# A change to a kernel

A Trainium2 kernel in Tile. Each change is traced through the code before it is run; then its result is given, and at the end why.

## The inputs

From the reference program:

~~~python
D_MODEL = 1024
BATCH = 1
SEQ = 1024
DEPTH = 2
N_META = 16
N_MIXERS = 2
N_A_LAYERS = (DEPTH + 1) // 2
N_B_LAYERS = DEPTH // 2
SC_WIDTH = 3
D_RNN = 1280
RG_BLOCKS = 10
RG_BLOCK_DIM = D_RNN // RG_BLOCKS
RG_CONV_WIDTH = 4
RG_C = 8.0
D_FF = 2816
FFN_CONV_WIDTH = 3
RMS_EPS = 1e-6
kernel_name = "hybrid_shortconv_rglru_convffn"
_first_inputs = setup_inputs
_narrow_inputs = setup_inputs
~~~

The reference program's inputs, by name, type and shape:

~~~text
x: float32 [1, 1024, 1024]
meta_tokens: float32 [16, 1024]
norm_mix_g: float32 [2, 1024]
norm_ffn_g: float32 [2, 1024]
final_norm_g: float32 [1024]
sc_w_in: float32 [1, 1024, 3072]
sc_conv_w: float32 [1, 3, 1024]
sc_w_out: float32 [1, 1024, 1024]
rg_w_in: float32 [1, 1024, 2560]
rg_conv_w: float32 [1, 4, 1280]
rg_conv_b: float32 [1, 1280]
rg_w_gate_a: float32 [1, 10, 128, 128]
rg_b_gate_a: float32 [1, 1280]
rg_w_gate_x: float32 [1, 10, 128, 128]
rg_b_gate_x: float32 [1, 1280]
rg_lambda: float32 [1, 1280]
rg_w_out: float32 [1, 1280, 1024]
ffn_w_up: float32 [2, 1024, 5632]
ffn_conv_w: float32 [2, 3, 5632]
ffn_w_down: float32 [2, 2816, 1024]
~~~

## The kernel

This version passes the check below.

~~~python
from contextlib import ExitStack
import concourse.bass as bass
import concourse.tile as tile
from concourse import mybir
from concourse._compat import with_exitstack
FP32 = mybir.dt.float32
F32R = mybir.dt.float32r
AF = mybir.ActivationFunctionType
ALU = mybir.AluOpType
ENG = mybir.EngineType
P = 128
D = 1024
KD = D // P
N_META = 16
SEQ = 1024
T = SEQ + N_META
D_RNN = 1280
NR = D_RNN // P
D_FF = 2816
NF = D_FF // P
EPS = 1e-6
ALL = (0, 260)
TAIL = (8, 258)
OUT = (N_META, 256)
ORDER = (1, 2, 6, 5, 7, 4, 3)
NJ = KD // 2
SC_GROUPS = (4, 4)
RG_GROUPS = (6, 4)
FF_GROUPS = ((9, 9, 4), (9, 10, 3))
LAST = ("ffn_w_down", 1, 2)
PIECE = 4
def sc_units():
    out = []
    for i in range(0, KD, 2):
        out += [("cv", i, KD + i, 2 * KD + i), ("cv", i + 1, KD + i + 1, 2 * KD + i + 1), ("b", i, i, i + 1)]
    return out
def rg_units():
    return [("rg", i, NR + i, i) for i in range(NR)]
def ff_units():
    return [("ff", i, i, NF + i) for i in range(NF)]
def unit_block(name, layer, m0, m1):
    tiles = []
    for odd, m in ((1, m0), (1, m1), (0, m1), (0, m0)):
        tiles += [(2 * j + odd, m) for j in range(NJ)]
    return (name, layer, tiles)
def unit_order(u0, n):
    out = [(u0, 1)]
    for u in range(u0, n):
        out += [(u, p) for p in (2, 6, 5, 7)]
        if u < n - 1:
            out.append((u + 1, 1))
        out += [(u, p) for p in (4, 3)]
    return out
def down_block(name, layer, groups, g):
    k0, n = sum(groups[:g]), groups[g]
    ks = range(k0, k0 + n)
    if (name, layer, g) == LAST:
        return (name, layer, [(k, m) for m in range(KD) for k in ks])
    return (name, layer, [(k, m + i) for m in range(0, KD, 2) for k in ks for i in range(2)])
def stages():
    return [
        ("sc_w_in", 0, sc_units(), "sc_w_out", SC_GROUPS),
        ("ffn_w_up", 0, ff_units(), "ffn_w_down", FF_GROUPS[0]),
        ("rg_w_in", 0, rg_units(), "rg_w_out", RG_GROUPS),
        ("ffn_w_up", 1, ff_units(), "ffn_w_down", FF_GROUPS[1]),
    ]
def plan():
    out = []
    for name, layer, units, down, groups in stages():
        out += [unit_block(name, layer, m0, m1) for _, _, m0, m1 in units]
        if name == "rg_w_in":
            out += [("gates", i, [None, None]) for i in range(NR)]
        for g in range(len(groups)):
            out.append(down_block(down, layer, groups, g))
    return out
def block_cols(b):
    return len(b[2]) * P
SMALL = {}
def _lay_out_small():
    at = 0
    for name, n in (
        ("g_mix0", KD), ("g_ffn0", KD), ("g_mix1", KD), ("g_ffn1", KD), ("g_fin", KD),
        ("sc_conv", 3 * KD), ("ff_conv0", 6 * NF), ("ff_conv1", 6 * NF), ("rg_conv", 4 * NR),
        ("rg_conv_b", NR), ("b_a", NR), ("b_x", NR), ("lam", NR),
    ):
        SMALL[name] = (at, n)
        at += n
    return at
N_SMALL = _lay_out_small()
@with_exitstack
def trunk_kernel(ctx: ExitStack, tc: tile.TileContext, xt: bass.AP, small: bass.AP, ws: bass.AP, out: bass.AP):
    nc = tc.nc
    keep = ctx.enter_context(tc.tile_pool(name="keep", bufs=1))
    wpool = ctx.enter_context(tc.tile_pool(name="wpool", bufs=2))
    xpool = ctx.enter_context(tc.tile_pool(name="xpool", bufs=28))
    rpool = ctx.enter_context(tc.tile_pool(name="rpool", bufs=9))
    dram = ctx.enter_context(tc.tile_pool(name="dram", bufs=1, space=bass.MemoryType.DRAM))
    psum = ctx.enter_context(tc.tile_pool(name="psum", bufs=4, space=bass.MemoryType.PSUM))
    ctx.enter_context(tc.manual_schedule(engines={ENG.PE}))
    def banks():
        return psum.tile([P, 2, 512], FP32, tag="ps", name="ps")
    def row(name, dtype=FP32):
        return rpool.tile([P, T], dtype, tag="row", name=name, padded_shape=[P, T + 4])
    def wide_row(name):
        return rpool.tile([P, T + 4], FP32, tag="row", name=name)
    def half(t, off, tok, s):
        a, n = tok
        return t[:, off + a:off + a + 4 * n].rearrange("p (b s n) -> p b s n", b=2, s=2)[:, :, s, :]
    def flat(t, n):
        return t[:, :2 * n].rearrange("p (b n) -> p b n", b=2)
    cv = keep.tile([P, N_SMALL], FP32, name="cv")
    nc.scalar.dma_start(cv, small)
    def col(name, i):
        at, n = SMALL[name]
        return cv[:, at + i:at + i + 1]
    ones = keep.tile([P, P], F32R, name="ones")
    nc.gpsimd.memset(ones.bitcast(FP32), 1.0 / D)
    eps = keep.tile([P, 1], FP32, name="eps")
    nc.gpsimd.memset(eps, EPS)
    rn = keep.tile([P, T], FP32, name="rn")
    sp8 = keep.tile([P, NR], FP32, name="sp8")
    nsp8 = keep.tile([P, NR], FP32, name="nsp8")
    def softplus_lam():
        with tc.tile_pool(name="lamp", bufs=1) as lp:
            at, n = SMALL["lam"]
            lam = cv[:, at:at + n]
            z = lp.tile([P, NR], FP32, name="z")
            w = lp.tile([P, NR], FP32, name="w")
            w2 = lp.tile([P, NR], FP32, name="w2")
            acc = lp.tile([P, NR], FP32, name="lacc")
            nc.vector.scalar_tensor_tensor(z, lam, -1.0, lam, op0=ALU.mult, op1=ALU.max)
            nc.scalar.activation(z, z, AF.Exp, scale=-1.0)
            nc.vector.tensor_scalar_add(w, z, 2.0)
            nc.vector.reciprocal(w, w)
            nc.vector.tensor_mul(w, w, z)
            nc.vector.tensor_mul(w2, w, w)
            nc.vector.tensor_scalar(acc, w2, 2.0 / 17.0, 2.0 / 15.0, op0=ALU.mult, op1=ALU.add)
            for d in (13.0, 11.0, 9.0, 7.0, 5.0, 3.0, 1.0):
                nc.vector.tensor_mul(acc, acc, w2)
                nc.vector.tensor_scalar_add(acc, acc, 2.0 / d)
            nc.vector.tensor_mul(acc, acc, w)
            nc.vector.tensor_scalar(w2, lam, -1.0, 0.0, op0=ALU.mult, op1=ALU.max)
            nc.vector.tensor_add(acc, acc, w2)
            nc.vector.tensor_scalar_mul(sp8, acc, 8.0)
            nc.vector.tensor_scalar_mul(nsp8, acc, -8.0)
    blocks = plan()
    offsets = [0]
    for b in blocks:
        offsets.append(offsets[-1] + P * block_cols(b))
    index = {}
    for q, b in enumerate(blocks):
        index.setdefault((b[0], b[1]), []).append(q)
    def block(q):
        return ws[offsets[q]:offsets[q + 1]].rearrange("(p n) -> p n", p=P)
    C = NJ * P
    def fetch(q, at, n):
        raw = wpool.tile([P, C], FP32, tag="wraw", name="wraw", bufs=5)
        nc.sync.dma_start(raw[:, :n], block(q)[:, at:at + n])
        return raw
    def split_weights(src, n):
        hi = wpool.tile([P, C], F32R, tag="whi", name="whi", bufs=6)
        lo = wpool.tile([P, C], F32R, tag="wlo", name="wlo", bufs=6)
        nc.scalar.copy(hi[:, :n], src)
        nc.vector.tensor_sub(lo[:, :n], src, hi[:, :n].bitcast(FP32))
        return hi, lo
    def staging(tag):
        return wpool.tile([P, T], FP32, tag=tag, name=tag, bufs=1)
    def plain_piece(q, at, n):
        state = {}
        def load():
            state["raw"] = fetch(q, at, n)
        return load, lambda: split_weights(state["raw"][:, :n], n)
    def raw_piece(q, at, n):
        state = {}
        def load():
            state["raw"] = wpool.tile([P, n], FP32, tag="wgate", name="wgate", bufs=2)
            nc.sync.dma_start(state["raw"], block(q)[:, at:at + n])
        return load, lambda: state["raw"]
    def unit_pieces(q):
        st = {}
        def load(p):
            if p == 1:
                st[11] = fetch(q, 3 * C, C)
                st["s13"] = staging("s13")
                nc.sync.dma_start(st["s13"][:, :2 * C], block(q)[:, 2 * C:4 * C])
                nc.gpsimd.dma_start(st["s13"][:, :2 * C], block(q)[:, C:3 * C], accum_op=ALU.add)
            elif p == 2:
                st[12] = fetch(q, 0, C)
            elif p == 4:
                st[22] = fetch(q, C, C)
        def make(p):
            if p == 6:
                s24 = st["s24"] = staging("s24")
                nc.vector.tensor_add(s24[:, :C], st["s13"][:, :C], st[11])
                nc.vector.tensor_add(s24[:, C:2 * C], s24[:, :C], st[12])
            src = {
                1: lambda: st[11], 2: lambda: st[12], 4: lambda: st[22],
                5: lambda: st["s13"][:, :C], 7: lambda: st["s13"][:, C:2 * C],
                6: lambda: st["s24"][:, :C], 3: lambda: st["s24"][:, C:2 * C],
            }[p]()
            return split_weights(src, C)
        return {p: (lambda p=p: load(p), lambda p=p: make(p)) for p in ORDER}
    program = []
    def step(pieces, fn):
        program.append((pieces, fn))
    def hook(fn):
        program.append((None, fn))
    def run():
        pieces = []
        for ps, _ in program:
            pieces += [p for p in ps or () if p not in pieces]
        made, state = {}, {"loaded": 0, "made": 0}
        def ahead(i, last):
            while state["loaded"] < min(max(i + 9, last + 1), len(pieces)):
                pieces[state["loaded"]][0]()
                state["loaded"] += 1
            while state["made"] < min(max(i + 6, last + 1), len(pieces)):
                p = pieces[state["made"]]
                made[p] = p[1]()
                state["made"] += 1
        for ps, fn in program:
            if ps is None:
                fn()
                continue
            if ps:
                at = [pieces.index(p) for p in ps]
                ahead(min(at), max(at))
            fn(*[made[p] for p in ps])
    def square(h, m, tok, engine, sq=None):
        a, e = tok[0], tok[0] + 4 * tok[1]
        if m == 0:
            nc.scalar.activation(rn[:, a:e], h[:, a:e], AF.Square)
            return
        sq = row("sq") if sq is None else sq
        nc.scalar.activation(sq[:, a:e], h[:, a:e], AF.Square)
        engine.tensor_add(rn[:, a:e], rn[:, a:e], sq[:, a:e])
    def temp(dtype=FP32):
        return wpool.tile([P, 2 * ALL[1]], dtype, tag="tt", name="tt", bufs=3)
    def add_norm(tok, after=None):
        a0, n = tok
        for b in range(2):
            parts = {}
            a = a0 + 2 * n * b
            def first(a=a, parts=parts):
                ah, al = temp(F32R), temp(F32R)
                nc.scalar.copy(ah[:, :2 * n], rn[:, a:a + 2 * n])
                nc.vector.tensor_sub(al[:, :2 * n], rn[:, a:a + 2 * n], ah[:, :2 * n].bitcast(FP32))
                parts["x"] = ah, al
            def second(a=a, parts=parts):
                ps = banks()
                for s in range(2):
                    for q, x in enumerate(parts["x"]):
                        nc.tensor.matmul(ps[:, s, :n], lhsT=ones, rhs=x[:, s * n:(s + 1) * n], start=(q == 0), stop=(q == 1))
                r = rn[:, a:a + 2 * n]
                nc.scalar.activation(r.rearrange("p (s n) -> p s n", s=2), ps[:, :, :n], AF.Sqrt, bias=eps)
                nc.vector.reciprocal(r, r)
                if after is not None:
                    after(a, a + 2 * n)
            hook(first)
            step((), second)
    X = {}
    def split_x(src, n):
        t = xpool.tile([P, 4 * ALL[1]], F32R, tag="x", name="x")
        hi, lo = t[:, :2 * n], t[:, 2 * ALL[1]:2 * ALL[1] + 2 * n]
        nc.scalar.copy(flat(hi, n), src)
        nc.vector.tensor_sub(flat(lo, n), src, flat(hi, n).bitcast(FP32))
        return hi, lo
    def quarters(h0, h1, tok):
        return [half(h, 0, tok, s) for h in (h0, h1) for s in range(2)]
    def plain_operands(j, h0, h1, tok, gain):
        a, n = tok
        for m, h in ((2 * j, h0), (2 * j + 1, h1)):
            nc.scalar.activation(h[:, a:a + 4 * n], h[:, a:a + 4 * n], AF.Copy, scale=col(gain, m))
        for p, b in zip((1, "12", 2, 3), quarters(h0, h1, tok)):
            X[p, j] = split_x(b, n)
    def sum_operands(j, h0, h1, tok):
        n = tok[1]
        b11, b12, b21, b22 = quarters(h0, h1, tok)
        t1, t2 = flat(temp(), n), flat(temp(), n)
        nc.vector.tensor_sub(t1, b11, b12)
        nc.vector.scalar_tensor_tensor(t2, t1, -1.0, b22, op0=ALU.mult, op1=ALU.subtract)
        X[6, j] = split_x(t2, n)
        X[5, j] = split_x(t1, n)
        t3 = flat(temp(), n)
        nc.vector.tensor_sub(t3, b22, b12)
        X[7, j] = split_x(t3, n)
        t4 = flat(temp(), n)
        nc.vector.scalar_tensor_tensor(t4, t2, -1.0, b21, op0=ALU.mult, op1=ALU.subtract)
        X[4, j] = split_x(t4, n)
    def up(name, layer, units, tok, n_plain, new_out, finish, between=lambda u: None, in_last=()):
        a, n = tok
        bank, outs = {}, {}
        qs = index[name, layer]
        def plain_unit(u, jobs, w):
            (a12l, a22l, a21l, a11l) = w
            rows_of = ((a11l, a12l), (a21l, a22l))
            for m, b, j in jobs:
                if j == 0:
                    bank[u, m, b] = banks()
                ps = bank[u, m, b]
                c, t = slice(j * P, (j + 1) * P), slice(b * n, (b + 1) * n)
                for s in range(2):
                    k = 0
                    for odd, (hi, lo) in enumerate(rows_of[m]):
                        xh, xl = X[((1, "12"), (2, 3))[odd][s], j]
                        for wt, x in ((hi, xh), (hi, xl), (lo, xh)):
                            nc.tensor.matmul(
                                ps[:, s, :n], lhsT=wt[:, c], rhs=x[:, t],
                                start=(j == 0 and k == 0), stop=(j == NJ - 1 and k == 5),
                            )
                            k += 1
                if j == NJ - 1:
                    with tc.high_priority():
                        if u not in outs:
                            outs[u] = [new_out(u, 0), new_out(u, 1)]
                        to, off = outs[u][m]
                        to = to[:, off + a + 2 * b * n:off + a + 2 * (b + 1) * n].rearrange("p (s n) -> p s n", s=2)
                        nc.scalar.activation(to, ps[:, :, :n], AF.Copy, scale=(1.0, -1.0)[m])
                        del bank[u, m, b]
        def product(u, p, w):
            which = {1: "a", 6: "a", 7: "a", 4: "a", 2: "b", 5: "c", 3: "c"}[p]
            first, last = p in (1, 2, 5), p in (4, 2, 3)
            if first:
                bank[u, which] = banks()
            ps = bank[u, which]
            hi, lo = w
            for j in range(NJ):
                c = slice(j * P, (j + 1) * P)
                xh, xl = X[p, j]
                for b in range(2):
                    t = slice(b * n, (b + 1) * n)
                    for r, (wt, x) in enumerate(((hi, xh), (hi, xl), (lo, xh))):
                        nc.tensor.matmul(
                            ps[:, b, :n], lhsT=wt[:, c], rhs=x[:, t],
                            start=(first and j == 0 and r == 0), stop=(last and j == NJ - 1 and r == 2),
                            skip_group_check=True,
                        )
            with tc.high_priority():
                take(u, p)
        def take(u, p):
            def quarter(m, s):
                t, off = outs[u][m]
                return half(t, off, tok, s)
            ga, gb, gc = (bank[u, k][:, :, :n] if (u, k) in bank else None for k in "abc")
            if p == 1:
                outs[u] = [new_out(u, 0)]
                nc.scalar.copy(quarter(0, 0), ga)
            elif p == 2:
                nc.vector.tensor_add(quarter(0, 0), gb, quarter(0, 0))
            elif p == 6:
                nc.scalar.copy(quarter(0, 1), ga)
            elif p == 7:
                outs[u].append(new_out(u, 1))
                nc.scalar.copy(quarter(1, 1), ga)
                nc.vector.tensor_add(quarter(1, 1), gc, quarter(1, 1))
            elif p == 4:
                nc.scalar.copy(quarter(1, 0), ga)
            elif p == 3:
                nc.vector.tensor_add(quarter(0, 1), gc, quarter(0, 1))
        def finish_unit(u):
            for k in "abc":
                bank.pop((u, k), None)
            finish(u, *(t for t, _ in outs.pop(u)))
        spots = [(m, b) for m in range(2) for b in range(2)]
        for u in range(n_plain):
            pieces = tuple(plain_piece(qs[u], c * C, C) for c in range(4))
            if u == 0:
                jobs = [(m, b, j) for j in range(NJ) for m, b in spots]
            else:
                jobs = [(m, b, j) for m, b in spots for j in range(NJ)]
            step(pieces, lambda *w, u=u, jobs=jobs: plain_unit(u, jobs, w))
        yield
        for u in range(n_plain):
            between(u)
            hook(lambda u=u: finish_unit(u))
        pieces = {u: unit_pieces(qs[u]) for u in range(n_plain, len(units))}
        calls = list(in_last)
        for u, p in unit_order(n_plain, len(units)):
            step((pieces[u][p],), lambda w, u=u, p=p: product(u, p, w))
            if u == len(units) - 1 and calls:
                hook(calls.pop(0))
            if p == 3:
                between(u)
                hook(lambda u=u: finish_unit(u))
        for c in calls:
            hook(c)
    def down(name, layer, groups, zd, tok, residual, ready, at=lambda g, m: None):
        a, n = tok
        e = a + 4 * n
        z, h = {}, {}
        starts = [sum(groups[:g]) for g in range(len(groups) + 1)]
        def bring(k):
            s = staging(("s13", "s24")[k % 2])
            nc.gpsimd.dma_start(s[:, a:e], zd[k][:, a:e])
            hi = xpool.tile([P, 4 * ALL[1]], F32R, tag="x", name="zh")
            lo = xpool.tile([P, 4 * ALL[1]], F32R, tag="x", name="zl")
            nc.scalar.copy(hi[:, a:e], s[:, a:e])
            nc.vector.tensor_sub(lo[:, a:e], s[:, a:e], hi[:, a:e].bitcast(FP32))
            z[k] = hi, lo
        def bring_some(ks):
            return lambda: [bring(k) for k in ks]
        def get_rows(ms):
            for m in ms:
                h[m] = row("h")
                nc.sync.dma_start(h[m][:, a:e], residual(m)[:, a:e])
        def products(ps, w, g, c):
            t = slice(a + c * n, a + (c + 1) * n)
            for i, (hi, lo, at_) in enumerate(w):
                zh, zl = z[starts[g] + i]
                k = slice(at_ * P, (at_ + 1) * P)
                for r, (wt, x) in enumerate(((hi, zh), (hi, zl), (lo, zh))):
                    nc.tensor.matmul(ps, lhsT=wt[:, k], rhs=x[:, t], start=(i == 0 and r == 0), stop=(i == len(w) - 1 and r == 2))
        ps_of = {}
        def pair(g, m, c, w):
            k1 = groups[g]
            for i in range(c, min(c + 2, k1)):
                zh, zl = z[starts[g] + i]
                for r in range(2):
                    k = slice((2 * (i - c) + r) * P, (2 * (i - c) + r + 1) * P)
                    for b in range(2):
                        if i == 0:
                            ps_of[r, b] = banks()
                        ps = ps_of[r, b]
                        for s in range(2):
                            t = slice(a + (2 * b + s) * n, a + (2 * b + s + 1) * n)
                            for q, (wt, x) in enumerate(((0, zh), (0, zl), (1, zh))):
                                nc.tensor.matmul(
                                    ps[:, s, :n], lhsT=w[wt][:, k], rhs=x[:, t],
                                    start=(i == 0 and q == 0), stop=(i == k1 - 1 and q == 2),
                                )
                        if i == k1 - 1:
                            t = h[m + r][:, a + 2 * b * n:a + 2 * (b + 1) * n].rearrange("p (s n) -> p s n", s=2)
                            with tc.high_priority():
                                nc.vector.tensor_add(t, ps[:, :, :n], t)
                    if i == k1 - 1 and g == len(groups) - 1:
                        ready(m + r, h)
        def last_in_chunks(g, *parts):
            k = groups[g]
            w = [(hi, lo, c) for hi, lo in parts for c in range(PIECE)]
            end = None
            for c in range(4):
                t = slice(a + c * n, a + (c + 1) * n)
                for m in range(KD):
                    if m == 4 and c:
                        end()
                    ps = banks()
                    products(ps[:, 0, :n], w[m * k:(m + 1) * k], g, c)
                    with tc.high_priority():
                        nc.vector.tensor_add(h[m][:, t], ps[:, 0, :n], h[m][:, t])
                    end = ready(m, h, c, t) or end
            end()
        def steps():
            hook(lambda: get_rows(range(2)))
            for g, k in enumerate(groups):
                q = index[name, layer][g]
                if (name, layer, g) == LAST:
                    step(tuple(plain_piece(q, c * C, C) for c in range(k * KD // PIECE)), lambda *w, g=g: last_in_chunks(g, *w))
                    break
                new = list(range(starts[g + 1], starts[g + 2])) if g + 1 < len(groups) else []
                for m in range(0, KD, 2):
                    if g == 0 and m + 2 < KD:
                        hook(lambda m=m: get_rows([m + 2, m + 3]))
                    if m == 2:
                        hook(bring_some(new[:14 - k]))
                        new = new[14 - k:]
                    for c in range(0, k, 2):
                        w = min(2, k - c) * 2 * P
                        step((plain_piece(q, (m * k + 2 * c) * P, w),), lambda w, g=g, m=m, c=c: pair(g, m, c, w))
                        if m == KD - 2:
                            hook(bring_some(new[:2]))
                            new = new[2:]
                    if m == KD - 2:
                        hook(bring_some(new))
                    at(g, m)
        first = list(range(groups[0]))
        return steps, [bring_some(first[i:i + 2]) for i in range(0, len(first), 2)]
    def conv(t, cin, off, wname, at, taps, a, e):
        for k in range(taps - 2, -1, -1):
            s = off - (taps - 1) + k
            nc.vector.scalar_tensor_tensor(
                t[:, a:e], cin[:, a + s:e + s], col(wname, at + k), t[:, a:e], op0=ALU.mult, op1=ALU.add
            )
    def spilled(name, n):
        return [dram.tile([P, T], FP32, name=f"{name}{i}") for i in range(n)]
    def next_operands(hd, tok, gain):
        a, e = tok[0], tok[0] + 4 * tok[1]
        def ready(m, h):
            nc.sync.dma_start(hd[m][:, a:e], h[m][:, a:e])
            square(h[m], m, tok, nc.vector if m >= KD - 2 else nc.gpsimd)
            j = m // 2
            if m % 2:
                plain_operands(j, h[m - 1], h[m], tok, gain)
            if m in (1, 3):
                sum_operands(j, h[m - 1], h[m], tok)
            if m == KD - 1:
                for j in (NJ - 2, NJ - 1):
                    sum_operands(j, h[2 * j], h[2 * j + 1], tok)
        return ready
    rn2 = {}
    def first_operands():
        h = {}
        for m in range(KD):
            h[m] = row("h")
            nc.sync.dma_start(h[m], xt[:, m, :])
            square(h[m], m, ALL, nc.vector, staging(("s13", "s24")[m % 2]))
            if m % 2:
                plain_operands(m // 2, h[m - 1], h[m], ALL, "g_mix0")
        for j in range(NJ):
            sum_operands(j, h[2 * j], h[2 * j + 1], ALL)
    def sc_out(u, m):
        if sc_units()[u][0] == "b" or m == 0:
            return row("c"), 0
        t = wide_row("cin")
        nc.gpsimd.memset(t[:, :2], 0.0)
        return t, 2
    zd0 = spilled("zsc", KD)
    us = {}
    def sc_finish(u, t0, t1):
        kind, i = sc_units()[u][:2]
        if kind == "cv":
            c, cin = t0, t1[:, 2:T + 2]
            nc.vector.scalar_tensor_tensor(cin, c, -1.0, cin, op0=ALU.mult, op1=ALU.mult)
            nc.vector.tensor_mul(cin, cin, rn2[0])
            nc.scalar.activation(c, cin, AF.Copy, scale=col("sc_conv", 3 * i + 2))
            conv(c, t1, 2, "sc_conv", 3 * i, 3, 0, T)
            nc.vector.tensor_mul(c, c, rn)
            us[i] = c
            return
        for k, (t, sign) in enumerate(((t0, 1.0), (t1, -1.0))):
            nc.vector.scalar_tensor_tensor(t, t, sign, us.pop(i + k), op0=ALU.mult, op1=ALU.mult)
            nc.sync.dma_start(zd0[i + k], t)
    def square_rn(a, e):
        if not rn2:
            rn2[0] = row("rn2")
        nc.vector.tensor_mul(rn2[0][:, a:e], rn[:, a:e], rn[:, a:e])
    hd = [spilled(f"h{i}_", KD) for i in range(3)]
    def mixer_then(up_args, norm, down_args, extra=None, at=None):
        steps, brings = down(*down_args, **({"at": at} if at else {}))
        gen = up(*up_args, **dict(extra or {}, in_last=brings))
        next(gen)
        add_norm(*norm)
        for _ in gen:
            pass
        steps()
    hook(first_operands)
    mixer_then(
        ("sc_w_in", 0, sc_units(), ALL, 2, sc_out, sc_finish), (ALL, square_rn),
        ("sc_w_out", 0, SC_GROUPS, zd0, ALL, lambda m: xt[:, m, :], next_operands(hd[0], ALL, "g_ffn0")),
    )
    def ffn(layer, tok, otok, src, ready):
        zd = spilled(f"zff{layer}_", NF)
        wconv = f"ff_conv{layer}"
        a, e = tok[0], T
        oa = otok[0]
        def new_out(u, m):
            t = wide_row("cin")
            if a == 0:
                nc.gpsimd.memset(t[:, :2], 0.0)
            return t, 2
        def finish(u, g, v):
            ts = []
            for part, (cin, sign) in enumerate(((g, 1.0), (v, -1.0))):
                c = cin[:, a + 2:e + 2]
                nc.vector.scalar_tensor_tensor(c, c, sign, rn[:, a:e], op0=ALU.mult, op1=ALU.mult)
                at = 3 * (part * NF + u)
                t = row("t")
                nc.scalar.activation(t[:, oa:], cin[:, oa + 2:e + 2], AF.Copy, scale=col(wconv, at + 2))
                conv(t, cin, 2, wconv, at, 3, oa, e)
                if part == 0:
                    nc.scalar.activation(t[:, oa:], t[:, oa:], AF.Silu)
                ts.append(t)
            tg, tv = ts
            nc.vector.tensor_mul(tv[:, oa:], tv[:, oa:], tg[:, oa:])
            nc.sync.dma_start(zd[u][:, oa:], tv[:, oa:])
        mixer_then(
            ("ffn_w_up", layer, ff_units(), tok, 1, new_out, finish), (tok,),
            ("ffn_w_down", layer, FF_GROUPS[layer], zd, otok, lambda m: src[m], ready),
        )
    hook(softplus_lam)
    ffn(0, ALL, ALL, hd[0], next_operands(hd[1], ALL, "g_mix1"))
    zd1 = spilled("zrg", NR)
    rg = {}
    gate_pieces = [raw_piece(q, 0, 2 * P) for layer in range(NR) for q in index["gates", layer]]
    def rg_out(u, m):
        if m:
            return row("g"), 0
        t = wide_row("cin")
        nc.gpsimd.memset(t[:, :3], 0.0)
        return t, 3
    def rg_finish(i, cin, g):
        r = cin[:, 3:T + 3]
        nc.vector.tensor_mul(r, r, rn)
        u = row("u")
        nc.scalar.activation(u, r, AF.Identity, scale=col("rg_conv", 4 * i + 3), bias=col("rg_conv_b", i))
        conv(u, cin, 3, "rg_conv", 4 * i, 4, 0, T)
        nc.vector.scalar_tensor_tensor(g, g, -1.0, rn, op0=ALU.mult, op1=ALU.mult)
        rg[i] = u, g
    def gates(i, w):
        u, g = rg.pop(i)
        n = ALL[1]
        ra, ix, th = row("ra"), row("ix"), row("th")
        for q, (bias, got) in enumerate((("b_a", ra), ("b_x", ix))):
            c = slice(q * P, (q + 1) * P)
            for b in range(2):
                ps = banks()
                for s in range(2):
                    t = slice((2 * b + s) * n, (2 * b + s + 1) * n)
                    nc.tensor.matmul(ps[:, s, :n], lhsT=w[:, c], rhs=u[:, t], start=True, stop=True)
                t = got[:, 2 * b * n:2 * (b + 1) * n].rearrange("p (s n) -> p s n", s=2)
                with tc.high_priority():
                    nc.scalar.activation(t, ps[:, :, :n], AF.Sigmoid, bias=col(bias, i))
        nc.gpsimd.tensor_mul(ix, ix, u)
        nc.scalar.activation(th, ra, AF.Tanh, scale=sp8[:, i:i + 1])
        nc.scalar.activation(ra, ra, AF.Exp, scale=nsp8[:, i:i + 1])
        nc.scalar.activation(u, ra, AF.Square)
        nc.vector.scalar_tensor_tensor(th, u, 1.0, th, op0=ALU.add, op1=ALU.mult)
        nc.scalar.activation(th, th, AF.Sqrt)
        a = TAIL[0]
        nc.scalar.activation(g[:, a:], g[:, a:], AF.Gelu_apprx_tanh)
        nc.vector.tensor_mul(ix, ix, th)
        nc.vector.tensor_tensor_scan(th, ra, ix, 0.0, op0=ALU.mult, op1=ALU.add)
        nc.vector.tensor_mul(g[:, a:], th[:, a:], g[:, a:])
        nc.sync.dma_start(zd1[i][:, a:], g[:, a:])
    def add_gates(i):
        step((gate_pieces[i],), lambda w: gates(i, w))
    mixer_then(
        ("rg_w_in", 0, rg_units(), ALL, 1, rg_out, rg_finish), (ALL,),
        ("rg_w_out", 0, RG_GROUPS, zd1, TAIL, lambda m: hd[1][m], next_operands(hd[2], TAIL, "g_ffn1")),
        extra={"between": lambda u: add_gates(u - 1) if u else None},
        at=lambda g, m: add_gates(NR - 1) if (g, m) == (0, 0) else None,
    )
    def give_out(m, h, t):
        nc.vector.scalar_tensor_tensor(h[m][:, t], h[m][:, t], col("g_fin", m), rn[:, t], op0=ALU.mult, op1=ALU.mult)
        nc.sync.dma_start(out[:, m, t.start - N_META:t.stop - N_META], h[m][:, t])
    def last_ready(m, h, c, t):
        n = t.stop - t.start
        if m == 0:
            nc.scalar.activation(rn[:, t], h[m][:, t], AF.Square)
        else:
            sq = wpool.tile([P, 2 * ALL[1]], FP32, tag="tt", name="sq", bufs=3)
            nc.scalar.activation(sq[:, :n], h[m][:, t], AF.Square)
            (nc.vector if c == 3 else nc.gpsimd).tensor_add(rn[:, t], rn[:, t], sq[:, :n])
        if m < KD - 1:
            return None
        def end():
            ps = banks()
            nc.tensor.matmul(ps[:, 0, :n], lhsT=ones.bitcast(FP32), rhs=rn[:, t], start=True, stop=True)
            nc.scalar.activation(rn[:, t], ps[:, 0, :n], AF.Sqrt, bias=eps)
            nc.vector.reciprocal(rn[:, t], rn[:, t])
            for m in range(KD):
                give_out(m, h, t)
        return end
    ffn(1, TAIL, OUT, hd[2], last_ready)
    run()
def _by_channel(v):
    import numpy as _np
    v = _np.asarray(v)
    rows = v.reshape(-1, v.shape[-1] // P, P)
    return rows.transpose(2, 1, 0).reshape(P, -1)
def _block(inputs, b):
    import numpy as _np
    if b[0] == "gates":
        both = [inputs["rg_w_gate_a"][0, b[1]], inputs["rg_w_gate_x"][0, b[1]]]
        return _np.concatenate(both, axis=1)
    name, layer, tiles = b
    w = inputs[name][layer]
    return _np.concatenate([w[k * P:(k + 1) * P, m * P:(m + 1) * P] for k, m in tiles], axis=1)
def kernel(**inputs):
    import numpy as _np
    import concourse.bacc as _bacc
    from concourse.bass_utils import run_bass_kernel_spmd as _run
    inputs = {k: _np.asarray(v) for k, v in inputs.items()}
    tokens = _np.concatenate([inputs["meta_tokens"], inputs["x"][0]], axis=0)
    xt = _np.ascontiguousarray(tokens.T.reshape(KD, P, T).transpose(1, 0, 2))
    parts = {
        "g_mix0": inputs["norm_mix_g"][0], "g_ffn0": inputs["norm_ffn_g"][0],
        "g_mix1": inputs["norm_mix_g"][1], "g_ffn1": inputs["norm_ffn_g"][1],
        "g_fin": inputs["final_norm_g"], "sc_conv": inputs["sc_conv_w"][0],
        "ff_conv0": inputs["ffn_conv_w"][0], "ff_conv1": inputs["ffn_conv_w"][1],
        "rg_conv": inputs["rg_conv_w"][0], "rg_conv_b": inputs["rg_conv_b"][0],
        "b_a": inputs["rg_b_gate_a"][0], "b_x": inputs["rg_b_gate_x"][0], "lam": inputs["rg_lambda"][0],
    }
    small = _np.ascontiguousarray(_np.concatenate([_by_channel(parts[n]) for n in SMALL], axis=1))
    ws = _np.concatenate([_block(inputs, b).reshape(-1) for b in plan()])
    arrays = {"in_xt": xt, "in_small": small, "in_ws": ws}
    nc = _bacc.Bacc("TRN2", target_bir_lowering=False, num_devices=1)
    args = [nc.dram_tensor(n, a.shape, mybir.dt.from_np(a.dtype), kind="ExternalInput").ap() for n, a in arrays.items()]
    args.append(nc.dram_tensor("out_0", (P, KD, SEQ), FP32, kind="ExternalOutput").ap())
    with tile.TileContext(nc) as tc:
        trunk_kernel(tc, *args)
    r = _run(nc, [arrays], core_ids=[0])
    got = r.results[0]["out_0"]
    return _np.ascontiguousarray(got.transpose(2, 1, 0).reshape(1, SEQ, D))
~~~

## The check

Each version is built for the chip and then run in the instruction-level simulator with its race detector on. The run must end, and the outputs must be finite and agree with the reference within bounds. A version can fail by a data race, a semaphore race, a deadlock, NaN or inf, wrong values, a read of memory that it has not written, or a refusal by the build. The simulator fills memory that was never written with NaN and refuses most reads of bytes that still belong to an earlier tile. Tile gives a tile its slot at its first write; tiles of one tag take their slots in the order in which the code first writes them, while other ready work may be reordered; a deadlock over slots is found when the kernel is built.

## Change 1, to the kernel above

~~~diff
--- before.py
+++ after.py
@@ -27,6 +27,7 @@
 SC_GROUPS = (4, 4)
 RG_GROUPS = (6, 4)
 FF_GROUPS = ((9, 9, 4), (9, 10, 3))
+PLAIN = {("sc_w_in", 0): 2, ("ffn_w_up", 0): 1, ("rg_w_in", 0): 1, ("ffn_w_up", 1): 1}
 LAST = ("ffn_w_down", 1, 2)
 PIECE = 4
 def sc_units():
@@ -38,11 +39,11 @@
     return [("rg", i, NR + i, i) for i in range(NR)]
 def ff_units():
     return [("ff", i, i, NF + i) for i in range(NF)]
-def unit_block(name, layer, m0, m1):
-    tiles = []
-    for odd, m in ((1, m0), (1, m1), (0, m1), (0, m0)):
-        tiles += [(2 * j + odd, m) for j in range(NJ)]
-    return (name, layer, tiles)
+def unit_block(name, layer, m0, m1, plain):
+    quads = [[(2 * j + 1, m0), (2 * j + 1, m1), (2 * j, m1), (2 * j, m0)] for j in range(NJ)]
+    if plain:
+        return (name, layer, [t for q in quads for t in q])
+    return (name, layer, [q[i] for i in range(4) for q in quads])
 def unit_order(u0, n):
     out = [(u0, 1)]
     for u in range(u0, n):
@@ -59,15 +60,15 @@
     return (name, layer, [(k, m + i) for m in range(0, KD, 2) for k in ks for i in range(2)])
 def stages():
     return [
-        ("sc_w_in", 0, sc_units(), "sc_w_out", SC_GROUPS),
-        ("ffn_w_up", 0, ff_units(), "ffn_w_down", FF_GROUPS[0]),
-        ("rg_w_in", 0, rg_units(), "rg_w_out", RG_GROUPS),
-        ("ffn_w_up", 1, ff_units(), "ffn_w_down", FF_GROUPS[1]),
+        ("sc_w_in", 0, sc_units(), PLAIN["sc_w_in", 0], "sc_w_out", SC_GROUPS),
+        ("ffn_w_up", 0, ff_units(), PLAIN["ffn_w_up", 0], "ffn_w_down", FF_GROUPS[0]),
+        ("rg_w_in", 0, rg_units(), PLAIN["rg_w_in", 0], "rg_w_out", RG_GROUPS),
+        ("ffn_w_up", 1, ff_units(), PLAIN["ffn_w_up", 1], "ffn_w_down", FF_GROUPS[1]),
     ]
 def plan():
     out = []
-    for name, layer, units, down, groups in stages():
-        out += [unit_block(name, layer, m0, m1) for _, _, m0, m1 in units]
+    for name, layer, units, n_plain, down, groups in stages():
+        out += [unit_block(name, layer, m0, m1, u < n_plain) for u, (_, _, m0, m1) in enumerate(units)]
         if name == "rg_w_in":
             out += [("gates", i, [None, None]) for i in range(NR)]
         for g in range(len(groups)):
@@ -210,21 +211,21 @@
         for ps, _ in program:
             pieces += [p for p in ps or () if p not in pieces]
         made, state = {}, {"loaded": 0, "made": 0}
-        def ahead(i, last):
-            while state["loaded"] < min(max(i + 9, last + 1), len(pieces)):
+        def ahead(i, last, loads=9, makes=6):
+            while state["loaded"] < min(max(i + loads, last + 1), len(pieces)):
                 pieces[state["loaded"]][0]()
                 state["loaded"] += 1
-            while state["made"] < min(max(i + 6, last + 1), len(pieces)):
+            while state["made"] < min(max(i + makes, last + 1), len(pieces)):
                 p = pieces[state["made"]]
                 made[p] = p[1]()
                 state["made"] += 1
-        for ps, fn in program:
+        for q, (ps, fn) in enumerate(program):
             if ps is None:
                 fn()
                 continue
             if ps:
                 at = [pieces.index(p) for p in ps]
-                ahead(min(at), max(at))
+                ahead(min(at), max(at), *((3, 2) if min(at) < NJ else ()))
             fn(*[made[p] for p in ps])
     def square(h, m, tok, engine, sq=None):
         a, e = tok[0], tok[0] + 4 * tok[1]
@@ -268,11 +269,17 @@
     def quarters(h0, h1, tok):
         return [half(h, 0, tok, s) for h in (h0, h1) for s in range(2)]
     def plain_operands(j, h0, h1, tok, gain):
-        a, n = tok
+        n = tok[1]
+        for i, (p, b) in enumerate(zip((1, "12", 2, 3), quarters(h0, h1, tok))):
+            g = col(gain, 2 * j + i // 2)
+            t = xpool.tile([P, 4 * ALL[1]], F32R, tag="x", name="x")
+            hi, lo = X[p, j] = t[:, :2 * n], t[:, 2 * ALL[1]:2 * ALL[1] + 2 * n]
+            nc.scalar.activation(flat(hi, n), b, AF.Copy, scale=g)
+            nc.vector.scalar_tensor_tensor(flat(lo, n), b, g, flat(hi, n).bitcast(FP32), op0=ALU.mult, op1=ALU.subtract)
+    def apply_gain(j, h0, h1, tok, gain):
+        a, e = tok[0], tok[0] + 4 * tok[1]
         for m, h in ((2 * j, h0), (2 * j + 1, h1)):
-            nc.scalar.activation(h[:, a:a + 4 * n], h[:, a:a + 4 * n], AF.Copy, scale=col(gain, m))
-        for p, b in zip((1, "12", 2, 3), quarters(h0, h1, tok)):
-            X[p, j] = split_x(b, n)
+            nc.scalar.activation(h[:, a:e], h[:, a:e], AF.Copy, scale=col(gain, m))
     def sum_operands(j, h0, h1, tok):
         n = tok[1]
         b11, b12, b21, b22 = quarters(h0, h1, tok)
@@ -287,25 +294,25 @@
         t4 = flat(temp(), n)
         nc.vector.scalar_tensor_tensor(t4, t2, -1.0, b21, op0=ALU.mult, op1=ALU.subtract)
         X[4, j] = split_x(t4, n)
-    def up(name, layer, units, tok, n_plain, new_out, finish, between=lambda u: None, in_last=()):
+    def up(name, layer, units, tok, n_plain, new_out, finish, between=lambda u: None, in_last=(), before_pair=lambda j: None, after_plain=lambda: None):
         a, n = tok
         bank, outs = {}, {}
         qs = index[name, layer]
-        def plain_unit(u, jobs, w):
-            (a12l, a22l, a21l, a11l) = w
-            rows_of = ((a11l, a12l), (a21l, a22l))
-            for m, b, j in jobs:
+        def plain_unit(u, j, w):
+            for m, b in ((0, 0), (0, 1), (1, 0), (1, 1)):
                 if j == 0:
                     bank[u, m, b] = banks()
                 ps = bank[u, m, b]
-                c, t = slice(j * P, (j + 1) * P), slice(b * n, (b + 1) * n)
+                t = slice(b * n, (b + 1) * n)
                 for s in range(2):
                     k = 0
-                    for odd, (hi, lo) in enumerate(rows_of[m]):
+                    for odd in range(2):
+                        c = ((3, 0), (2, 1))[m][odd]
+                        hi, lo = (x[:, c * P:(c + 1) * P] for x in w)
                         xh, xl = X[((1, "12"), (2, 3))[odd][s], j]
                         for wt, x in ((hi, xh), (hi, xl), (lo, xh)):
                             nc.tensor.matmul(
-                                ps[:, s, :n], lhsT=wt[:, c], rhs=x[:, t],
+                                ps[:, s, :n], lhsT=wt, rhs=x[:, t],
                                 start=(j == 0 and k == 0), stop=(j == NJ - 1 and k == 5),
                             )
                             k += 1
@@ -361,24 +368,24 @@
             for k in "abc":
                 bank.pop((u, k), None)
             finish(u, *(t for t, _ in outs.pop(u)))
-        spots = [(m, b) for m in range(2) for b in range(2)]
         for u in range(n_plain):
-            pieces = tuple(plain_piece(qs[u], c * C, C) for c in range(4))
+            for j in range(NJ):
+                if u == 0:
+                    hook(lambda j=j: before_pair(j))
+                step((plain_piece(qs[u], j * C, C),), lambda w, u=u, j=j: plain_unit(u, j, w))
             if u == 0:
-                jobs = [(m, b, j) for j in range(NJ) for m, b in spots]
-            else:
-                jobs = [(m, b, j) for m, b in spots for j in range(NJ)]
-            step(pieces, lambda *w, u=u, jobs=jobs: plain_unit(u, jobs, w))
-        yield
-        for u in range(n_plain):
-            between(u)
-            hook(lambda u=u: finish_unit(u))
+                hook(after_plain)
         pieces = {u: unit_pieces(qs[u]) for u in range(n_plain, len(units))}
         calls = list(in_last)
         for u, p in unit_order(n_plain, len(units)):
             step((pieces[u][p],), lambda w, u=u, p=p: product(u, p, w))
             if u == len(units) - 1 and calls:
                 hook(calls.pop(0))
+            if (u, p) == (n_plain, 6):
+                yield
+                for v in range(n_plain):
+                    between(v)
+                    hook(lambda v=v: finish_unit(v))
             if p == 3:
                 between(u)
                 hook(lambda u=u: finish_unit(u))
@@ -399,10 +406,6 @@
             z[k] = hi, lo
         def bring_some(ks):
             return lambda: [bring(k) for k in ks]
-        def get_rows(ms):
-            for m in ms:
-                h[m] = row("h")
-                nc.sync.dma_start(h[m][:, a:e], residual(m)[:, a:e])
         def products(ps, w, g, c):
             t = slice(a + c * n, a + (c + 1) * n)
             for i, (hi, lo, at_) in enumerate(w):
@@ -420,6 +423,8 @@
                     for b in range(2):
                         if i == 0:
                             ps_of[r, b] = banks()
+                        if i == k1 - 1 and g == b == 0:
+                            h[m + r] = row("h")
                         ps = ps_of[r, b]
                         for s in range(2):
                             t = slice(a + (2 * b + s) * n, a + (2 * b + s + 1) * n)
@@ -431,7 +436,12 @@
                         if i == k1 - 1:
                             t = h[m + r][:, a + 2 * b * n:a + 2 * (b + 1) * n].rearrange("p (s n) -> p s n", s=2)
                             with tc.high_priority():
-                                nc.vector.tensor_add(t, ps[:, :, :n], t)
+                                if g:
+                                    nc.vector.tensor_add(t, ps[:, :, :n], t)
+                                else:
+                                    nc.scalar.copy(t, ps[:, :, :n])
+                    if i == k1 - 1 and g == 0:
+                        nc.gpsimd.dma_start(h[m + r][:, a:e], residual(m + r)[:, a:e], accum_op=ALU.add)
                     if i == k1 - 1 and g == len(groups) - 1:
                         ready(m + r, h)
         def last_in_chunks(g, *parts):
@@ -450,7 +460,6 @@
                     end = ready(m, h, c, t) or end
             end()
         def steps():
-            hook(lambda: get_rows(range(2)))
             for g, k in enumerate(groups):
                 q = index[name, layer][g]
                 if (name, layer, g) == LAST:
@@ -458,8 +467,6 @@
                     break
                 new = list(range(starts[g + 1], starts[g + 2])) if g + 1 < len(groups) else []
                 for m in range(0, KD, 2):
-                    if g == 0 and m + 2 < KD:
-                        hook(lambda m=m: get_rows([m + 2, m + 3]))
                     if m == 2:
                         hook(bring_some(new[:14 - k]))
                         new = new[14 - k:]
@@ -486,27 +493,36 @@
         a, e = tok[0], tok[0] + 4 * tok[1]
         def ready(m, h):
             nc.sync.dma_start(hd[m][:, a:e], h[m][:, a:e])
+            j = m // 2
+            pair = (j, h[m - 1], h[m], tok) if m % 2 else None
+            if m == KD - 1:
+                plain_operands(*pair, gain)
             square(h[m], m, tok, nc.vector if m >= KD - 2 else nc.gpsimd)
-            j = m // 2
-            if m % 2:
-                plain_operands(j, h[m - 1], h[m], tok, gain)
+            if m % 2 and m < KD - 1:
+                plain_operands(*pair, gain)
             if m in (1, 3):
-                sum_operands(j, h[m - 1], h[m], tok)
+                apply_gain(*pair, gain)
+                sum_operands(*pair)
             if m == KD - 1:
                 for j in (NJ - 2, NJ - 1):
-                    sum_operands(j, h[2 * j], h[2 * j + 1], tok)
+                    pair = j, h[2 * j], h[2 * j + 1], tok
+                    apply_gain(*pair, gain)
+                    sum_operands(*pair)
         return ready
     rn2 = {}
-    def first_operands():
-        h = {}
-        for m in range(KD):
-            h[m] = row("h")
-            nc.sync.dma_start(h[m], xt[:, m, :])
-            square(h[m], m, ALL, nc.vector, staging(("s13", "s24")[m % 2]))
-            if m % 2:
-                plain_operands(m // 2, h[m - 1], h[m], ALL, "g_mix0")
+    h0 = {}
+    def first_operands(j):
+        for m in range(2 * j, 2 * j + 2):
+            h0[m] = row("h")
+            nc.sync.dma_start(h0[m], xt[:, m, :])
+        plain_operands(j, h0[2 * j], h0[2 * j + 1], ALL, "g_mix0")
+    def first_rest():
         for j in range(NJ):
-            sum_operands(j, h[2 * j], h[2 * j + 1], ALL)
+            pair = j, h0[2 * j], h0[2 * j + 1], ALL
+            for m in range(2 * j, 2 * j + 2):
+                square(h0[m], m, ALL, nc.vector, staging(("s13", "s24")[m % 2]))
+            apply_gain(*pair, "g_mix0")
+            sum_operands(*pair)
     def sc_out(u, m):
         if sc_units()[u][0] == "b" or m == 0:
             return row("c"), 0
@@ -542,10 +558,10 @@
         for _ in gen:
             pass
         steps()
-    hook(first_operands)
     mixer_then(
         ("sc_w_in", 0, sc_units(), ALL, 2, sc_out, sc_finish), (ALL, square_rn),
         ("sc_w_out", 0, SC_GROUPS, zd0, ALL, lambda m: xt[:, m, :], next_operands(hd[0], ALL, "g_ffn0")),
+        extra={"before_pair": first_operands, "after_plain": first_rest},
     )
     def ffn(layer, tok, otok, src, ready):
         zd = spilled(f"zff{layer}_", NF)
~~~

### Trace

1. The diff in order.
 - `PLAIN` table; `unit_block` gets a quad-major tile order when `plain`; `stages`/`plan` pass `n_plain`.
 - `ahead` gets `loads`, `makes`; (3, 2) while `min(at) < NJ`.
 - `plain_operands` writes x tiles straight from unscaled rows; `apply_gain` is new and scales rows in place.
 - `up`: plain units become one step per j (tags whi/wlo, ps, row); hooks `before_pair`, `after_plain`; the `yield` moves behind product `(n_plain, 6)`.
 - `down`: `get_rows` is gone; group 0 writes `h` by `nc.scalar.copy`, then an accumulating DMA adds the residual.
 - `next_operands`, `first_operands`, `first_rest`: order of square, plain, gain, sums.

2. Does the weight layout match its reader? For plain, quad j is `(2j+1,m0),(2j+1,m1),(2j,m1),(2j,m0)`, four tiles of 128 columns, so 512 = C. Piece j is `plain_piece(qs[u], j * C, C)`: exactly quad j; j=3 covers 1536..2047. The reader takes `((3, 0), (2, 1))[m][odd]`: m=0 even is slot 3 = (2j,m0), odd is slot 0 = (2j+1,m0); m=1 even slot 2 = (2j,m1), odd slot 1 = (2j+1,m1). The right tiles meet operands (1,"12") for even and (2,3) for odd. Non-plain order `[q[i] for i in range(4) for q in quads]` gives the old list. `PLAIN` 2,1,1,1 equals the counts in the `mixer_then` calls.

3. PSUM in `plain_unit`. Each (m,b) takes one two-bank tile at j=0; s picks its own bank. `start` is true at j=0,k=0 and `stop` at j=3,k=5, per bank. Four tiles fill the four slots. Unit 1 at j=0 waits for unit 0's copies; the PE order is fixed, so those copies must not depend on unit 1. Step 5 tests this.

4. Weight slots. Unit 0, i=0: loaded 3, made 2; i=3: loaded 6, made 5; i=4: loaded 13, made 10, so pieces 4..9 are live in six whi/wlo slots, and 0..3 have their last reader earlier in PE order. Piece 8 is (2,1), whose load takes `s13`; that is coded after `first_rest`, which uses `s13` for m=0,2,4,6. Piece 10, (2,6), is made at i=5, when `st[11]`, `st[12]` and `s13` are already loaded. Every `made[p]` exists, since `max(i + makes, last + 1)` covers it.

5. Slots for x and row in the first stage: can they lock? Plain operands take 16 of 28 x slots; sums for j=0,1,2 take 12, total 28. The sums of j=3 wait for the four "12" tiles, last read by unit 1. Rows: h0 takes 8 of 9; `outs[0]` needs two, unit 1 two more. The second `outs[0]` row waits for h0[0], whose last reader is `sum_operands` j=0, which needs no row and has x slots. Sums j=0..2 free h0[0..5], so unit 0 and unit 1 evacuate, with h0[6],h0[7] plus four output rows = 6. Unit 1 then finishes, "12" tiles free, and sums j=3 run. ACT and DVE are not manual, so a blocked x write need not hold up copies. The `tt` slots kept by j=3 are wanted next only by `add_norm`, coded after product (2,6). No cycle.

6. Does the PE reach `add_norm` with what it needs? Order is (2,1),(2,2),(2,6), then norm. Product 6 needs `X[6,3]`, freed by unit 1, earlier on the PE. `second` needs rn from all eight squares; those use staging, not x slots. Banks: a live, b drained by `take`, two norm tiles, then c: at most four. Rows: four for units 0 and 1, one for unit 2, one rn2.

7. Is rn normalised before finishes read it? The generator stops at `yield`, `add_norm` appends its hooks, then `between(v)` and `finish_unit(v)` are appended. Unit 2 ("b") finishes at p=3, after units 0 and 1 set `us[0]`, `us[1]`. For rg, `between(0)` adds nothing and `between(1)` adds gates 0 after `finish_unit(0)` set `rg[0]`.

8. Gain and squares. Plain: hi = round(b·g) and lo = b·g − hi, both from unscaled b; quarters 0,1 use column 2j and 2,3 use 2j+1 through `i // 2`. `apply_gain` comes after square and plain in each place: `first_rest` for every pair; `next_operands` at m=1, m=3 and, for j=2,3, at m=7. Each pair is scaled once, and the `hd` store is issued earlier, so it takes unscaled values. Operands: ACT Copy with a [P,1] scale, and a DVE op with two SBUF tensors at partition 0; shapes [P,2,n] agree.

9. The residual. At i == k1-1, g = 0, b = 0, `h[m + r] = row("h")`; for b=0 and b=1 the ACT copy writes 2n columns each, thus all of a..a+4n before `nc.gpsimd.dma_start(..., accum_op=ALU.add)`. The Trainium skill's DMA page puts accumulation on GpSimd only, and warns that nothing holds the bytes between its read and write. Could the g=1 `tensor_add` or the copy overlap it? All touch the same tile, so the recorded dependencies make the DMA wait for the copies and the g=1 add wait for the DMA's completion. Every stage has at least two groups, so `ready` never runs on g=0. Odd k=9: c=8 runs only i=8, which still fires.

10. Sources of the residual: xt full; `hd[0]` 0..1040; `hd[1]` written 0..1040, read 8..1040; `hd[2]` written 8..1040, read 16..1040. All written. Destination 4160 bytes per partition is 1040 fp32, under the 2048-element figure of the same DMA page.

11. Rows in `down`: h rows now arrive in pairs at evacuation, so gates(9) meets h0,h1 plus u,g,ra,ix,th = 7, of 9. Later eight h plus one `sq` = 9, and `sq` frees on its own add. At the hand-over, 16 plain + 12 sums = 28 x tiles after z is freed; the last four sums wait for "12", read by plain unit 0, which needs only plain operands. Rows for its outputs come from h[0..3], freed after sums at m=1,3. That closes too.

12. Weighing: no wrong index, unwritten read or cycle followed. The riskiest new access is the accumulating DMA into `h`, closed by the copies covering all of a..e first and by the tile's dependencies on both sides; next is the exact 28-slot fit of step 5. Forecast: it passes.

Verdict before the run: it passes the check (chance of passing: 83 in 100).

### Result

The version passed the check. It also gave the right result on a Trainium2 chip.

## Why change 1 passed

A near version deadlocked:

~~~text
DeadlockException: Deadlock detected!
Tile s13_522 (needed by I-523, InstActivation from kernel.py::236) is waiting for a slot of tag 's13' (without tag= or offset=, a tile's tag is its name) of pool 'wpool' (bufs=1); all of that tag's slots are held by s13_415.
Tile s24_553 (needed by I-554, InstActivation from kernel.py::236) is waiting for a slot of tag 's24' (without tag= or offset=, a tile's tag is its name) of pool 'wpool' (bufs=1); all of that tag's slots are held by s24_525.
[cut]
~~~

From that version to this one:

~~~diff
--- before.py
+++ after.py
@@ -226,5 +226,5 @@
             if ps:
                 at = [pieces.index(p) for p in ps]
-                ahead(min(at), max(at), *((3, 2) if min(at) < NJ - 1 else ()))
+                ahead(min(at), max(at), *((3, 2) if min(at) < NJ else ()))
             fn(*[made[p] for p in ps])
     def square(h, m, tok, engine, sq=None):
~~~

The tightest place is tag `s13`, with one slot in `wpool`. `first_rest` now runs as a hook after unit 0's four steps, and its squares for m = 2, 4, 6 write `s13`. Piece 8, product (2,1), also takes `s13` when loaded, and holds it until the makes for 6, 5 and 7 have read it. With `min(at) < NJ`, step i = 3 loads 6 pieces, so piece 8 is loaded only at i = 4, after the `first_rest` hook; first writes then run squares first, unit 2 second.

The near version has `NJ - 1`, so step 3 uses the defaults 9 and 6: 12 pieces loaded, 9 made. Piece 8's `s13` then precedes `first_rest`. Its reader `make(6)`, piece 10, is made at i = 5 and needs `s24`, queued behind the squares' `s24` tiles. The `rn` additions form a chain, so those of m = 3, 5 and 7 cannot clear until the blocked `s13` square of m = 2 runs: a cycle.

The message fits: s13_522 waits for s13_415, likely unit 2's staging tile. s24_553 waits for s24_525, likely m = 5 behind m = 3, whose addition follows m = 2. The rule is the one given under The check: tiles of a tag take slots in first-write order.

The trace in hindsight. Step 4 decided it: it found that piece 8's load takes `s13` and is coded after `first_rest`. It did not work out what an earlier load would do. One false detail, also step 4: "`first_rest`, which uses `s13` for m=0,2,4,6". At m = 0 `square` writes `rn` and returns, so that staging tile is never written; the uses are m = 2, 4, 6. The build settles the slot doubts of steps 5, 6 and 11, and the simulator run the residual ordering of step 9. The chip run gave the right result.

To carry over. When a prefetch depth or a hook's position changes, find the first step at which a prefetched load takes a one-slot tag, and check whether another user of that tag is coded between that load and its last reader.
